# A change to a kernel

A Trainium2 kernel in raw Bass. Each change is traced through the code before it is run; then its result is given, and at the end why.

## The inputs

From the reference program:

~~~python
D_MODEL = 1024
BATCH = 1
SEQ = 1024
DEPTH = 2
DEC_BATCH = 8
DEC_SEQ = 8
PAST_LEN = 4096
PAGE_SIZE = 128
HEAD_DIM = 64
GMLP_HEADS = 8
GMLP_WIDTH = GMLP_HEADS * HEAD_DIM
CHUNK = 128
ATTN_HEADS = 8
KV_HEADS = 2
GQA_GROUP = ATTN_HEADS // KV_HEADS
ATTN_WIDTH = ATTN_HEADS * HEAD_DIM
KV_WIDTH = KV_HEADS * HEAD_DIM
WINDOW = 128
ROPE_THETA = 10000.0
MIX_WIDTH = GMLP_WIDTH + ATTN_WIDTH
IN_WIDTH = 2 * GMLP_WIDTH + ATTN_WIDTH + 2 * KV_WIDTH
D_FF = 2816
CONV_WIDTH = 3
LN_EPS = 1e-5
DEEPNORM_ALPHA = (2.0 * DEPTH) ** 0.25
DEEPNORM_BETA = (8.0 * DEPTH) ** -0.25
NEG_INF = -1e30
kernel_name = "hybrid_gmlp_swa_sink_convffn_deepnorm_step"
_drawn_inputs = setup_inputs
def setup_inputs(seed: int = 0) -> dict:
    key = jax.random.key(seed)
    ks = jax.random.split(key, 24)
    def nrm(k, shape, scale):
        return jax.random.normal(k, shape, jnp.float32) * scale
    return {
        "x_prompt": nrm(ks[0], (BATCH, SEQ, D_MODEL), 1.0),
        "x_sample": nrm(ks[1], (DEC_BATCH, DEC_SEQ, D_MODEL), 1.0),
        "cache_swa_k": nrm(ks[2], (DEPTH, DEC_BATCH, WINDOW, KV_HEADS, HEAD_DIM), 1.0),
        "cache_swa_v": nrm(ks[3], (DEPTH, DEC_BATCH, WINDOW, KV_HEADS, HEAD_DIM), 1.0),
        "cache_conv": nrm(ks[4], (DEPTH, DEC_BATCH, CONV_WIDTH - 1, 2 * D_FF), 1.0),
        "w_in": nrm(ks[5], (DEPTH, D_MODEL, IN_WIDTH), D_MODEL ** -0.5),
        "gmlp_ln_g": 1.0 + nrm(ks[6], (DEPTH, GMLP_HEADS, HEAD_DIM), 0.02),
        "gmlp_ln_b": nrm(ks[7], (DEPTH, GMLP_HEADS, HEAD_DIM), 0.02),
        "w_spatial": nrm(ks[8], (DEPTH, GMLP_HEADS, CHUNK, CHUNK), 0.5 * CHUNK ** -0.5),
        "b_spatial": 1.0 + nrm(ks[9], (DEPTH, GMLP_HEADS, CHUNK), 0.02),
        "attn_sinks": nrm(ks[10], (DEPTH, ATTN_HEADS), 0.5),
        "w_out": nrm(ks[11], (DEPTH, MIX_WIDTH, D_MODEL), MIX_WIDTH ** -0.5 * DEEPNORM_BETA),
        "ln1_g": 1.0 + nrm(ks[12], (DEPTH, D_MODEL), 0.02),
        "ln1_b": nrm(ks[13], (DEPTH, D_MODEL), 0.02),
        "w_up": nrm(ks[14], (DEPTH, D_MODEL, 2 * D_FF), D_MODEL ** -0.5),
        "conv_w": nrm(ks[15], (DEPTH, CONV_WIDTH, 2 * D_FF), CONV_WIDTH ** -0.5),
        "conv_b": nrm(ks[16], (DEPTH, 2 * D_FF), 0.02),
        "w_down": nrm(ks[17], (DEPTH, D_FF, D_MODEL), D_FF ** -0.5 * DEEPNORM_BETA),
        "ln2_g": 1.0 + nrm(ks[18], (DEPTH, D_MODEL), 0.02),
        "ln2_b": nrm(ks[19], (DEPTH, D_MODEL), 0.02),
    }
def setup_inputs(seed=0):
    import zlib
    import numpy as np
    out = dict(_drawn_inputs(seed))
    spreads = {}
    factors = {'gmlp_ln_g': 2.733,
     'gmlp_ln_b': 2.867,
     'b_spatial': 8.0,
     'attn_sinks': 8.0,
     'conv_b': 6.132}
    for name, (base, spread) in spreads.items():
        noise = np.random.default_rng([zlib.crc32(name.encode()), seed]).standard_normal(out[name].shape)
        drawn = base * np.exp(spread * noise) if base else spread * noise
        out[name] = __import__('jax').numpy.asarray(drawn.astype(out[name].dtype))
    for name, factor in factors.items():
        out[name] = (out[name] * factor).astype(out[name].dtype)
    return out
~~~

## The kernel

This version passes the check below. Parts that the changes do not touch are left out, as marked.

~~~python
from contextlib import ExitStack
import numpy as np
import concourse.bass as bass
from concourse import mybir
F32 = mybir.dt.float32
F32R = mybir.dt.float32r
ACT = mybir.ActivationFunctionType
ALU = mybir.AluOpType
AX = mybir.AxisListType
P = 128
D, SEQ, DEPTH, DB, DS = 1024, 1024, 2, 8, 8
HD, HEADS, KV, WINDOW, PAST = 64, 8, 2, 128, 4096
DFF = 2816
NS = DB * DS
T = SEQ + NS
KD = D // P
HK = KD // 2
NB = SEQ // P
HT = SEQ // 2
HS = NS // 2
HW_ = HT + HS
CH = [(0, 384), (384, 768), (768, T)]
INT = 14
NZ = 10
FT = DFF // P
UPT = 2 * FT
ORDER = [0, 1, 2, 3, 4, 5, 10, 11, 12, 13, 6, 7, 8, 9]
T_ZV, T_K, T_V, T_ZU, T_Q = 0, 4, 5, 6, 10
# ... lines 29 to 31 left out
SCALE = HD ** -0.5
NEG = -1e30
XS = 4
# ... lines 35 to 45 left out
C0 = HS - 2
SA = HS + SEQ
# ... lines 48 to 53 stand in the diff
def tokens(t):
    return P if t < NB else NS
# ... lines 56 to 58 left out
        at = 1 if b == 0 else GM_V * (b - 1) + 5
    elif step == GM_V:
        at = GM_V * (b + 1) + (0 if last else 1)
    elif step <= 4 or last:
        at = GM_V * b + step
    else:
        at = GM_V * b + step + 1
# ... lines 66 to 103 left out
def trunk(nc, x_prompt, x_sample, cache_k, cache_v, cache_conv, w_in, gmlp_g, gmlp_b, w_spatial,
# ... lines 105 to 108 left out
    with ctx:
        base = 16512
        cursor = [base]
        def at(name, shape, off, dt=F32):
            return nc.alloc_sbuf_tensor_at(name, shape, dt, offset=off)
# ... lines 114 to 118 left out
        def new(name, shape, dt=F32):
            off = cursor[0]
            cursor[0] += size(shape)
            return at(name, shape, off, dt)
        par = new("par", [P, UPT, 20])
        lnp = new("lnp", [P, 4 * KD])
        lnraw = new("lnraw", [P, P])
# ... lines 126 to 132 stand in the diff
        nsink = new("nsink", [P, HEADS])
        sinkp = new("sinkp", [P, 1])
        nsinkp = new("nsinkp", [P, 1])
        zero2 = new("zero2", [P, 2])
        gst = new("gst", [P, 3, HEADS])
        ast = new("ast", [P, 6, HEADS])
        sst = new("sst", [P, 6, 4])
# ... lines 140 to 149 left out
        f_off = x_off + 2 * KD * T * 4
        h_off = f_off + 37888
        e_off = h_off + 14336
        end = nc.sbuf_usable_end
# ... lines 154 to 169 left out
        hT = at("hT", [P, INT, T], h_off)
# ... lines 171 to 178 left out
        a_off = f_off + 18432
# ... lines 180 to 185 left out
        rows = at("rows", [32, UPT * P], f_off + 14336)
        xin = [at(f"xin{i}", [P, D], f_off + 4096 * i) for i in range(XS)]
        wsraw = at("wsraw", [P, HEADS, P], h_off + 13 * 4352)
        Sb = at("Sb", [P, HEADS, 2 * P], f_off)
        pTb = at("pTb", [P, 2, HEADS, P], f_off + 8192)
# ... lines 191 to 202 stand in the diff
        btf = at("btf", [P, 40, HW_], x_off)
        ba = at("ba", [P, 16, HW_], f_off + 17408, F32R)
        assert f_off + 17408 + 16 * HW_ * 4 <= e_off
        rzc = [at("rzc0", [P, D], e_off), at("rzc1", [P, D], e_off + 4096), at("rzc2", [P, D], mask_off)]
        u_off = e_off + 3 * 4096
        gu = [at(f"gu{i}", [P, 2, UWX], u_off + 9152 * i) for i in range(2)]
# ... lines 209 to 216 stand in the diff
        gain = [at(f"gain{i}", [P, D], u_off + 4096 * i) for i in range(4)]
        rzd = [at(f"rzd{i}", [P, D], u_off + 16384 + 4096 * i) for i in range(3)]
        z_scr = nc.dram_tensor("z_scr", [T, D], F32, kind="Internal").ap()
        y_scr = nc.dram_tensor("y_scr", [T, D], F32, kind="Internal").ap()
        a_scr = nc.dram_tensor("a_scr", [FT, P, CV], F32, kind="Internal").ap()
        ps = ctx.enter_context(nc.psum_tensor("ps", [P, 8, 512], F32))
        S = {}
        for n in ("id_landed const_landed x_landed0 x_landed1 x_landed2 x_landed3 x_tr x_hi x_lo par_landed cs_landed bd_landed bd_zero par_tr "
                  "par_ev wt_tr wt_ev wt_ok wa_landed0 wa_landed1 w_hi w_lo in_done in_ev zu_ev zu_gelu gated "
                  "g_dve g_pe g_act gv_out k_sw k_rot q_sw0 q_sw1 q_rot a_sm a_max a_m a_neg a_vr a_exp a_den a_rd a_nrm "
                  "a_ptev a_oev pe_vtr pe_s pe_tr pe_pv kv_tr kv_ev kv_out kvc_landed s_pe s_dve s_act s_out c_out pad_ok "
                  "m_hi m_lo wc_landed0 wc_landed1 wc_landed2 wc_landed3 c_hused c_used c_done rz_landed0 rz_landed1 rz_landed2 "
# ... lines 229 to 235 stand in the diff
            if count > 0:
                eng.wait_ge(S[name], count)
# ... lines 238 to 268 left out
        def block_of(f, b):
            s0 = (2 + 2 * f) % 4
            which, k0 = {B_11: (0, 0), B_12: (0, HK), B_S2: (0, 0), B_S1: (1, 0), B_22: (1, HK), B_S3: (1, HK), B_S4: (0, HK)}[b]
# ... lines 272 to 296 left out
        def _(sp):
            sp.dma_start(ident[:], c_ident).then_inc(S["id_landed"], 16)
            def pair_in(l, j):
# ... lines 300 to 304 left out
                dst, sm = wraw[j % 2], S[f"wa_landed{j % 2}"]
# ... lines 306 to 343 left out
            def act_cols(l, d):
# ... lines 345 to 350 left out
                c0 = 384 * g
                c1 = c0 + 384 if g < 2 else CV
                sp.dma_start(araw[d % 4][:, 0:c1 - c0], a_scr[k, :, c0:c1]).then_inc(S[f"ar_landed{d % 4}"], 16)
            def x_rows(l, t):
                i, n = slot_of(0, t), CORD.index(t)
                if l == 0:
                    src = x_prompt[0, rows_of(t), :] if t < NB else x_sample.rearrange("b t d -> (b t) d")
                else:
                    sp.wait_ge(S[f"y_out{t % 3}"], 16 * (l * 3 - 3 + t // 3 + 1))
                    src = y_scr[rows_of(t), :]
                if n >= 3:
# ... lines 362 to 368 stand in the diff
                sp.wait_ge(S["ln_z"], c_n(l, t) + 1)
                sp.dma_start(z_scr[rows_of(t), :], rzc[i][0:tokens(t), :]).then_inc(S[f"z_out{i}"], 16)
            def z_back(l, t):
                if t >= 3:
                    sp.wait_ge(S[f"y_out{t % 3}"], 16 * (l * 3 + t // 3))
                    if l < DEPTH - 1:
                        sp.wait_ge(S["x_tr"], (l + 1) * NTOK + t - 2)
                n = CORD.index(t)
                sp.wait_ge(S[f"z_out{n % 3}"], 16 * (l * 3 + n // 3 + 1))
# ... lines 378 to 384 stand in the diff
            def y_rows(l, t):
                sp.wait_ge(S["ln_y"], l * NTOK + t + 1)
                if l < DEPTH - 1:
                    dst = y_scr[rows_of(t), :]
                else:
# ... lines 390 to 402 stand in the diff
            for b in range(NB + 1):
                if b >= XS:
                    sp.wait_ge(S["x_tr"], b - XS + 1)
                src = x_prompt[0, rows_of(b), :] if b < NB else x_sample.rearrange("b t d -> (b t) d")
                if b == 1:
                    pair_in(0, 0)
                sp.dma_start(xin[b % XS][0:tokens(b), :], src).then_inc(S[f"x_landed{b % XS}"], 16)
            def body(l):
# ... lines 411 to 416 left out
                for dst, src in ((mask[:], c_mask), (smask[:], c_smask), (selS[0:HEADS, :], c_sel)):
                    sp.dma_start(dst, src).then_inc(S["const_landed"], 16)
# ... lines 419 to 427 left out
                for half in range(2):
                    src = b_spatial[l].rearrange("(j r) t -> r j t", r=2)[half]
                    sp.dma_start(bT[64 * half:64 * half + 64, :, :], src.partition_broadcast(64)).then_inc(pl, 16)
# ... lines 431 to 446 left out
                for qd in range(4):
                    o = 32 * (qd ^ 1)
                    sp.dma_start(swk[32 * qd:32 * qd + 32, :], hT[o:o + 32, T_K, :]).then_inc(S["k_sw"], 16)
                pair_in(l, 5)
                sp.wait_ge(S["g_dve"], gm_at(l * (NB + 1), NB, 9))
                sp.dma_start(o_gv[l].rearrange("b t h d -> (b t) (h d)"), cb[0:NS, :]).then_inc(S["gv_out"], 16)
                pair_in(l, 6)
                def swap_q(b):
                    if b >= 2:
                        sp.wait_ge(S["q_rot"], 3 * (l * NB + b - 2) + 3)
                    for qd in range(4):
                        o = 32 * (qd ^ 1)
                        sp.dma_start(swq[b % 2][32 * qd:32 * qd + 32, :, 0:tokens(b)],
                                     hT[o:o + 32, T_Q:T_Q + 4, rows_of(b)]).then_inc(S[f"q_sw{b % 2}"], 16)
# ... lines 461 to 477 left out
                sp.dma_start(kraw[:], cache_k[l].rearrange("b s k d -> s b (k d)")).then_inc(S["kvc_landed"], 16)
                sp.dma_start(vc[:], cache_v[l].rearrange("b s k d -> s b (k d)")).then_inc(S["kvc_landed"], 16)
                out_row(l, 4)
                sp.wait_ge(S["kv_ev"], l + 1)
                sp.dma_start(o_kp[l, 0].rearrange("s k d -> s (k d)"), ktok[:]).then_inc(S["kv_out"], 16)
# ... lines 483 to 489 stand in the diff
                                     kvs[8 * b:8 * b + 8, 128 * n:128 * n + 128]).then_inc(S["s_out"], 16)
# ... lines 491 to 508 left out
                for f in range(FT):
                    if f >= 1 and f + 1 < FT:
                        up_cols(l, f + 1)
                    if f == FT - 1:
                        for d in range(4):
                            down_row(l, d)
                        for d in range(4):
# ... lines 516 to 534 stand in the diff
                        z_back(l, 3 * g + k - 14)
                if l < DEPTH - 1:
# ... lines 537 to 541 left out
            for q in range(3):
                sp.wait_ge(S[f"y_out{q}"], 16 * 3 * DEPTH)
                sp.wait_ge(S[f"z_out{q}"], 16 * 3 * DEPTH)
            sp.wait_ge(S["gv_out"], 16 * DEPTH)
# ... lines 546 to 552 stand in the diff
            pool.memset(epsT[:], EPS).then_inc(S["pad_ok"], 1)
# ... lines 554 to 564 left out
            def rotate(l, b):
# ... lines 566 to 576 left out
                pool.tensor_tensor(swq[p][:], swq[p][:], sinT[:, cols].unsqueeze(1).to_broadcast([P, 4, P]), ALU.mult).then_inc(S["q_rot"], 1)
                pool.wait_ge(S["q_rot"], 3 * n + 2)
                pool.tensor_tensor(qr[p][:], qr[p][:], swq[p][:], ALU.add).then_inc(S["q_rot"], 1)
# ... lines 580 to 659 left out
        def _(act):
# ... lines 661 to 681 left out
            def x_hi(l, t):
                act.wait_ge(S["x_tr"], l * NTOK + t + 1)
                src = x_bank(l, t).rearrange("p b (k t) -> p b k t", t=P)[:, :, :, 0:tokens(t)]
                act.activation(xh[:, :, rows_of(t)].rearrange("p (b k) t -> p b k t", b=2), src, ACT.Copy).then_inc(S["x_hi"], 1)
# ... lines 686 to 715 left out
            def operand_hi(l, t, part):
                if part == 0:
# ... lines 718 to 724 stand in the diff
                    act.wait_ge(S["c_done"], l * NTOK + 6)
# ... lines 726 to 733 left out
                elif part == 0:
                    act.activation(ba[:, 0:8, 0:HS], mix[:, :, SEQ:SEQ + HS], ACT.Copy).then_inc(S["xo_hi"], 1)
# ... lines 736 to 740 left out
                else:
                    act.activation(bt[:, 0:4, HT:HW_], mix[:, HK:KD, SEQ + HS:T], ACT.Copy).then_inc(S["xo_hi"], 1)
# ... lines 743 to 763 left out
            def snap(l, f):
                n = l * FT + f
# ... lines 766 to 772 stand in the diff
                area = x[:, :, SA:UW].rearrange("p w (b t) -> p w b t", t=2 + DS)
                act.wait_ge(S["u_c21"], n + 1)
                act.wait_ge(S["u_c12"], n + 1)
                act.activation(area[:, :, DB // 2:DB, 2:2 + DS], x[:, :, SA:SA + HS].rearrange("p w (b t) -> p w b t", t=DS), ACT.Copy)\
# ... lines 777 to 782 left out
                act.activation(x[:, :, C0:HS], zero2[:].unsqueeze(1).to_broadcast([P, 2, 2]), ACT.Copy).then_inc(S["up_in"], 1)
            def tap_gate(l, f):
                n = l * FT + f
                act.wait_ge(S["up_in"], n + 1)
# ... lines 787 to 822 left out
            def body(l):
# ... lines 824 to 879 left out
                for b in range(NB):
# ... lines 881 to 892 left out
                    for hf in range(2):
                        for sl in range(2):
                            k = 4 * n + 2 * hf + sl
                            act.wait_ge(S["pe_tr"], k + 1)
                            src = ps[:, 4 + sl, :].rearrange("p (k c) -> p k c", k=2)
                            dst = pTb[:, sl, :, :].rearrange("p (k f j) q -> p k f (j q)", k=2, f=2)[:, :, hf, :]
                            act.activation(dst, src, ACT.Copy).then_inc(S["a_ptev"], 1)
# ... lines 900 to 905 left out
                for g in range(3):
                    for kk in range(KD):
# ... lines 908 to 915 stand in the diff
                        else:
# ... lines 917 to 936 left out
                        c = KD * g + kk
# ... lines 938 to 944 stand in the diff
                t0, t1, t2 = C3[2]
# ... lines 946 to 1009 left out
        def _(dve):
            def x_lo(l, t):
                dve.wait_ge(S["x_hi"], l * NTOK + t + 1)
                src = x_bank(l, t).rearrange("p b (k t) -> p b k t", t=P)[:, :, :, 0:tokens(t)]
                dst, hi = (x[:, :, rows_of(t)].rearrange("p (b k) t -> p b k t", b=2) for x in (xl, xh))
                dve.tensor_tensor(dst, src, hi.bitcast(F32), ALU.subtract).then_inc(S["x_lo"], 1)
            def m_lo(l, op):
                k0, k1, t0, t1 = M_OPS[op]
                dve.wait_ge(S["m_hi"], len(M_OPS) * l + op + 1)
                dve.tensor_tensor(m_part(op, 1), mix[:, k0:k1, P * t0:P * t0 + tokens(t0) * (t1 - t0)],
                                  m_part(op, 0).bitcast(F32), ALU.subtract).then_inc(S["m_lo"], 1)
# ... lines 1021 to 1095 left out
            def operand_lo(l, t, part):
                dve.wait_ge(S["xo_hi"], xo_n(l, t, part))
                if t < HK:
                    cols = slice(HS + P * t, HS + P * t + P)
                    dst, src, hi = ba[:, 8:16, cols], mix[:, :, rows_of(t)], ba[:, 0:8, cols]
                elif t < NB and part < 2:
                    cols, q = first_cols(t), 8 * part
                    dst, src, hi = bt[:, 24 + q:32 + q, cols], btf[:, 24 + q:32 + q, cols], bt[:, 4 + q:12 + q, cols]
                elif t < NB:
                    cols = slice(P * (t - HK), P * (t - HK) + P)
                    dst, src, hi = bt[:, 20:24, cols], mix[:, HK:KD, rows_of(t)], bt[:, 0:4, cols]
                elif part == 0:
                    dst, src, hi = ba[:, 8:16, 0:HS], mix[:, :, SEQ:SEQ + HS], ba[:, 0:8, 0:HS]
                elif part == 1:
# ... lines 1110 to 1112 left out
                    dst, src, hi = bt[:, 24:40, cols], btf[:, 24:40, cols], bt[:, 4:20, cols]
                else:
                    dst, src, hi = bt[:, 20:24, HT:HW_], mix[:, HK:KD, SEQ + HS:T], bt[:, 0:4, HT:HW_]
# ... lines 1116 to 1134 left out
            def joined(l, f, out):
# ... lines 1136 to 1145 left out
                elif out == "v":
                    dve.wait_ge(S["u_u2"], n + 1)
                    dve.tensor_tensor(g2, u1, done(B_S1), ALU.add).then_inc(S["u_v"], 1)
                elif out == "u3":
                    dve.wait_ge(S["u_v"], n + 1)
                    dve.tensor_tensor(u1, u1, done(B_S3), ALU.add).then_inc(S["u_u3"], 1)
                elif out == "c22":
                    dve.wait_ge(S["u_v"], n + 1)
                    dve.tensor_tensor(u2, g2, done(B_S3), ALU.add).then_inc(S["u_c22"], 1)
                elif out == "c21":
                    dve.wait_ge(S["u_u3"], n + 1)
                    dve.tensor_tensor(u1, u1, done(B_22), ALU.add).then_inc(S["u_c21"], 1)
                else:
                    dve.wait_ge(S["u_c22"], n + 1)
                    dve.tensor_tensor(g2, g2, done(B_S4), ALU.add).then_inc(S["u_c12"], 1)
# ... lines 1161 to 1168 left out
            def conv_up(l, f):
# ... lines 1170 to 1174 left out
                dve.scalar_tensor_tensor(out=hu[:], in0=x[:, C0 + 2:C0 + 2 + CV], scalar=par[:, FT + f, 18:19], in1=hu[:], op0=ALU.mult, op1=ALU.add)\
                    .then_inc(S["cv_u"], 1)
            def product(l, f):
                n = l * FT + f
# ... lines 1179 to 1190 stand in the diff
                dve.wait_ge(S["d_hi"], l * DNU + d + 1)
                s = dn_slot(d)
# ... lines 1193 to 1204 left out
            def body(l):
# ... lines 1206 to 1215 left out
                dve.tensor_scalar(nsink[:], sinkb[:], -1.0, None, ALU.mult).then_inc(S["par_ev"], 1)
# ... lines 1217 to 1294 left out
                def softmax_in(b, hf):
# ... lines 1296 to 1305 left out
                    dve.scalar_tensor_tensor(out=ast[:, 1, hs], in0=ast[:, 0, hs], scalar=-1.0, in1=nsink[:, hs],
                                             op0=ALU.mult, op1=ALU.min).then_inc(S["a_m"], 1)
                    dve.wait_ge(S["a_m"], k + 1)
                    dve.tensor_tensor(ast[:, 2, hs], ast[:, 1, hs], sinkb[:, hs], ALU.add).then_inc(S["a_neg"], 1)
                def softmax_out(b, hf):
                    k, hs = 2 * (l * NB + b) + hf, slice(4 * hf, 4 * hf + 4)
                    dve.wait_ge(S["a_exp"], k + 1)
                    dve.tensor_tensor(ast[:, 5, hs], ast[:, 3, hs], ast[:, 4, hs], ALU.add).then_inc(S["a_den"], 1)
# ... lines 1314 to 1318 left out
                def gate(pair):
# ... lines 1320 to 1322 left out
                    dve.tensor_tensor(zu, zu, hT[:, T_ZV + 2 * pair:T_ZV + 2 * pair + 2, :], ALU.mult).then_inc(S["gated"], 1)
# ... lines 1324 to 1334 left out
                m_lo(l, 0)
                dve.wait_ge(S["kv_tr"], l + 1)
                dve.tensor_copy(ktok[:], ps[:, 7, P:2 * P]).then_inc(S["kv_ev"], 1)
# ... lines 1338 to 1354 stand in the diff
                    e = dve.tensor_tensor(qs[:, j], q_in, cosT[:, SEQ:T].rearrange("p (b t) -> p b t", t=DS), ALU.mult)
# ... lines 1356 to 1391 stand in the diff
                    joined_rz(l, 0, t1)
# ... lines 1393 to 1410 left out
                for f in range(FT):
# ... lines 1412 to 1426 left out
                        block_lo(l, f + 1, B_S1)
# ... lines 1428 to 1434 stand in the diff
                        act_lo(l, 1)
# ... lines 1436 to 1443 left out
                for d in range(DNU):
# ... lines 1445 to 1453 left out
                    elif d == 1:
# ... lines 1455 to 1461 stand in the diff
                        scaled(l, 1, 3 * g - 3 + k)
# ... lines 1463 to 1465 left out
                    if g and l < DEPTH - 1 and k in X_TURN:
# ... lines 1467 to 1476 left out
        def _(pe):
# ... lines 1478 to 1484 left out
            def turn_x(l, t):
                q, bank = tokens(t), x_bank(l, t)
                if l == 0:
                    pe.wait_ge(S[f"x_landed{t % XS}"], 16 * (t // XS + 1))
                    src = xin[t % XS]
                    if t >= 2:
                        pe.wait_ge(S["x_lo"], t - 1)
                else:
# ... lines 1493 to 1496 left out
                    src = rzd[t % 3]
# ... lines 1498 to 1515 left out
            def body(l):
# ... lines 1517 to 1650 left out
                pe.transpose(ps[:, 7, P:2 * P], hT[:, T_K, rows_of(NB - 1)], ident[:]).then_inc(S["kv_tr"], 1)
                sp_ = S["s_pe"]
                def samp_turn():
# ... lines 1654 to 1702 stand in the diff
                def out_lo(c):
                    pe.wait_ge(S["w_lo"], l * WIO + INT + c + 1)
                    return rl[c % 2]
                def out_part(g, i, kk, low, right, start=False, stop=False):
# ... lines 1707 to 1713 left out
                for g in range(3):
                    for kk in range(KD - 2):
                        right = out_hi(KD * g + kk)
                        for i in range(3):
                            if kk == 0 and g:
                                pe.wait_ge(S["ln_r"], ln_n(l, 0, C3[g - 1][i]) + 1)
                            if g == 0 and i == 0 and kk in (0, HK):
                                pe.wait_ge(S["m_lo"], len(M_OPS) * l + 1 + kk // HK)
                            elif g == 1 and kk == 0:
                                pe.wait_ge(S["m_lo"], len(M_OPS) * l + (3, 4, 6)[i])
                            elif g == 2 and kk == 0 and i == 0:
                                pe.wait_ge(S["m_lo"], len(M_OPS) * l + 5)
# ... lines 1726 to 1729 left out
                        right = out_lo(KD * g + kk)
# ... lines 1731 to 1738 left out
                    for i in range(3):
# ... lines 1740 to 1745 left out
                                out_part(g, i, kk, 0, out_lo(KD * g + kk)).then_inc(S["c_used"], 1)
# ... lines 1747 to 1754 stand in the diff
                t1, t2, t3, t4 = ([(bt[:, 4 + 4 * i + k, :], bt[:, 24 + 4 * i + k, :]) for k in range(HK)] for i in range(4))
                def times(f, b, right):
                    pe.wait_ge(S["u_lop" if on_pool(f, b) else "u_lov"], lo_n(l, f, b))
                    out = up_ps(f, b)
                    for k in range(HK):
                        lh_, ll_ = bh[b][:, k, :], bl[b][:, k, :]
                        rh_, rl_ = right[k]
                        for m, (lhs, rhs) in enumerate(((lh_, rh_), (lh_, rl_), (ll_, rh_))):
                            for n in range(2):
# ... lines 1764 to 1775 stand in the diff
                    if f == 0:
# ... lines 1777 to 1787 left out
                    if f == 0:
                        turn_z(l, C3[2][1])
                        turn_z(l, C3[2][2])
# ... lines 1791 to 1797 stand in the diff
                    times(f, B_S1, t1)
# ... lines 1799 to 1818 left out
                for g in range(3):
                    for k in range(FT - 2):
                        unit = down_unit(FT * g + k)
                        for i in (1, 2, 0) if g == 0 and k == 0 else range(3):
                            if k == 0 and g:
                                pe.wait_ge(S["ln_r"], ln_n(l, 1, 3 * g - 3 + i) + 1)
                            elif k == 0:
# ... lines 1826 to 1833 stand in the diff
                    for i in range(3):
# ... lines 1835 to 1840 left out
def constants():
# ... lines 1842 to 1847 left out
    sinT = np.concatenate([-sin, sin] * 2, axis=0).astype(np.float32)
    q, k = np.arange(P)[:, None], np.arange(P)[None, :]
    prev = np.where(k > q, 0.0, NEG)
    cur = np.where(k <= q, 0.0, NEG)
    none = np.full((P, P), NEG)
# ... lines 1853 to 1859 stand in the diff
    sel = (head[None, :] == np.arange(HEADS)[:, None]).astype(np.float32)
    return dict(c_cos=cosT, c_sin=sinT, c_mask=mask, c_smask=smask, c_ident=ident, c_sel=sel)
_INS = ["x_prompt", "x_sample", "cache_swa_k", "cache_swa_v", "cache_conv", "w_in", "gmlp_ln_g", "gmlp_ln_b", "w_spatial",
        "b_spatial", "attn_sinks", "w_out", "ln1_g", "ln1_b", "w_up", "conv_w", "conv_b", "w_down", "ln2_g", "ln2_b"]
_OUTS = [(1, SEQ, D), (DB, DS, D), (DEPTH, 1, WINDOW, KV, HD), (DEPTH, 1, WINDOW, KV, HD), (DEPTH, 1, 2, 2 * DFF),
# ... lines 1865 to 1882 left out
~~~

## The check

Each version is built for the chip and then run in the instruction-level simulator with its race detector on. The run must end, and the outputs must be finite and agree with the reference within bounds. A version can fail by a data race, a semaphore race, a deadlock, NaN or inf, wrong values, a read of memory that it has not written, or a refusal by the build. The simulator fills memory that was never written with NaN and refuses most reads of bytes that still belong to an earlier tile. The race detector takes semaphore waits and drains, with what follows from them, as order. Queue order serves between TensorE's matmuls and transposes, except in the row-tile case below; on another engine it does not order a compute instruction's write after an earlier compute instruction's read, whatever the distance. It also counts as data races, when nothing orders them, two engines on one PSUM bank and 32-partition quadrant, reads included; two matmuls from different row tiles of one tiling mode into one bank and quadrant; and two Pool instructions in which different Q7 cores both read or both write the same 16 partitions, the cores being counted from each operand's start partition. A wait on an engine's compute instruction covers its earlier compute instructions. Most reads of SBUF or PSUM bytes last written under another tensor's name are refused, padding included.

## Change 1, to the kernel above

~~~diff
--- before.py
+++ after.py
@@ -48,6 +48,8 @@
 UW = SA + DB * (2 + DS)
 CV = UW - 2 - C0
 UWX = UW + 8
+RB = 6
+NRB = (FT + RB - 1) // RB
 B_11, B_12, B_S2, B_S1, B_S3, B_22, B_S4 = range(7)
 SPLIT = [B_11, B_12, B_S2, B_S1, B_22, B_S3, B_S4]
 SUMS = [B_S1, B_S2, B_S4, B_S3]
@@ -126,7 +128,7 @@
         ident = new("ident", [P, P])
         mask_off = cursor[0]
         mask = new("mask", [P, 3, 2 * P])
-        smask = new("smask", [P, P + DS])
+        smask = new("smask", [P, P + 4 * NS])
         selS = new("selS", [P, P])
         sink8 = new("sink8", [P, 1])
         sinkb = new("sinkb", [P, HEADS])
@@ -191,12 +193,11 @@
         kvs = at("kvs", [NS, 2 * P], a_off + 12800)
         ktok = at("ktok", [P, P], a_off + 8704)
         kraw = at("kraw", [P, DB, P], f_off)
-        kcT = at("kcT", [P, DB, P + DS], f_off + 4096)
-        vc = at("vc", [P, DB, P], f_off + 8448)
-        Ss = at("Ss", [P, 4, P + DS], f_off + 12544)
-        pTs = at("pTs", [P, 4, P], f_off + 14720)
-        pTn = at("pTn", [DS, 4, P], f_off + 16768)
-        vnew = [at("vnew0", [DS, 4, P], a_off + 16896), at("vnew1", [DS, 4, P], a_off + 4352)]
+        kcT = at("kcT", [P, DB, P + NS], f_off + 4096)
+        vc = at("vc", [P, DB, P], f_off + 10240)
+        Ss = at("Ss", [P, 4, P + NS], f_off + 14336)
+        pTs = at("pTs", [P, 4, P], a_off + 16896)
+        pTn = at("pTn", [NS, 4, P], a_off + 4352)
         mix = hT[:, MIX:MIX + KD, :]
         mrow = at("mrow", [P, 32, HW_], x_off, F32R)
         bt = at("bt", [P, 40, HW_], x_off, F32R)
@@ -209,8 +210,9 @@
         s1t = at("s1t", [P, HW_], e_off + 9600)
         hg = [at(f"hg{i}", [P, CV], u_off + 18304 + 4416 * i) for i in range(2)]
         hu = at("hu", [P, CV], u_off + 27136)
-        rowst = at("rowst", [90, 4, P], u_off + 31552)
-        assert u_off + 31552 + 2048 <= end, (u_off + 31552 + 2048, end)
+        rcol = at("rcol", [P, 2, 18 * RB], u_off + 31552)
+        rowst = [at(f"rowst{i}", [18 * RB, 2, P], u_off + 32416 + 1024 * i) for i in range(2)]
+        assert u_off + 32416 + 2048 <= end, (u_off + 32416 + 2048, end)
         araw = [at(f"araw{i}", [P, 384], f_off + 17408 + 1536 * i) for i in range(4)]
         ah = [at(f"ah{i}", [P, 384], f_off + 23552 + 1536 * i, F32R) for i in range(3)]
         al = [at(f"al{i}", [P, 384], f_off + 28160 + 1536 * i, F32R) for i in range(3)]
@@ -229,7 +231,7 @@
                   "ln_r ln_s ln_bn ln_ag ln_sd ln_rs ln_nm ln_z z_tr xf_ev xf_dv z_out0 z_out1 z_out2 t_sum xo_hi xo_lo "
                   "wu_landed0 wu_landed1 u_hi u_lop u_lov u_sum u_p snap_g up_mv up_in "
                   "u_u2 u_c11 u_u3 u_v u_c22 u_c21 u_c12 tap_g tap_u cv_g1 cv_g cv_u1 cv_u gelu prod a_out0 a_out1 "
-                  "rows_pe rows_ev rows_out wd_landed0 wd_landed1 wd_landed2 wd_landed3 ar_landed0 ar_landed1 ar_landed2 ar_landed3 "
+                  "rows_cp rows_pe rows_ev rows_out wd_landed0 wd_landed1 wd_landed2 wd_landed3 ar_landed0 ar_landed1 ar_landed2 ar_landed3 "
                   "d_hi d_lo a_hi a_lo d_used d_done gain_landed xp1 xp ln_y1 ln_y y_out0 y_out1 y_out2").split():
             S[n] = ctx.enter_context(nc.semaphore(n))
         def after(eng, name, count):
@@ -362,7 +364,7 @@
                     sp.wait_ge(S["z_tr"], l * NTOK + n - 2)
                     sp.wait_ge(S[f"z_out{i}"], 16 * (l * 3 + n // 3))
                 elif i == 2:
-                    sp.wait_ge(S["s_dve"], 18 * l + 10)
+                    sp.wait_ge(S["s_dve"], 16 * l + 8)
                 sp.dma_start(rzc[i][0:tokens(t), :], src).then_inc(S[f"rz_landed{i}"], 16)
             def z_rows(l, t):
                 i = slot_of(0, t)
@@ -378,7 +380,7 @@
                 sp.dma_start(rzd[t % 3][0:tokens(t), :], z_scr[rows_of(t), :]).then_inc(S[f"rz_landed{t % 3}"], 16)
             def gains(l, n):
                 if n == 0:
-                    sp.wait_ge(S["rows_out"], 96 * (FT // 2) * (l + 1))
+                    sp.wait_ge(S["rows_cp"], FT * (l + 1))
                     for q in range(2):
                         sp.wait_ge(S[f"a_out{q}"], 16 * (FT // 2) * (l + 1))
                 sp.dma_start(gain[n][:], (ln1_g, ln1_b, ln2_g, ln2_b)[n][l].partition_broadcast(P)).then_inc(S["gain_landed"], 16)
@@ -390,13 +392,13 @@
                     dst = y_prompt[0, rows_of(t), :] if t < NB else y_sample.rearrange("b t d -> (b t) d")
                 sp.dma_start(dst, rzd[t % 3][0:tokens(t), :]).then_inc(S[f"y_out{t % 3}"], 16)
             def conv_rows(l, i):
-                sp.wait_ge(S["rows_ev"], l * FT + 2 * i + 2)
-                for n in range(2):
-                    c0 = DFF * n + 256 * i
-                    src = rowst[:, 2 * n:2 * n + 2, :].rearrange("r j p -> r (j p)")
-                    sp.dma_start(o_cp[l, 0, :, c0:c0 + 256], src[0:2]).then_inc(S["rows_out"], 16)
-                    for r in range(2):
-                        sp.dma_start(o_cs[l, :, r, c0:c0 + 256], src[10 + r:90:10]).then_inc(S["rows_out"], 16)
+                sp.wait_ge(S["rows_ev"], l * NRB + i + 1)
+                n = min(RB, FT - RB * i)
+                for m in range(18):
+                    b, r = m // 2 - 1, m % 2
+                    out = o_cp[l, 0, r] if b < 0 else o_cs[l, b, r]
+                    out = out.rearrange("(w f c) -> f w c", w=2, c=P)[RB * i:RB * i + n]
+                    sp.dma_start(out, rowst[i % 2][RB * m:RB * m + n]).then_inc(S["rows_out"], 16)
             def act_rows(l, f):
                 sp.wait_ge(S["prod"], l * FT + f + 1)
                 sp.dma_start(a_scr[f], hg[f % 2][:]).then_inc(S[f"a_out{f % 2}"], 16)
@@ -483,7 +485,7 @@
                 sp.dma_start(o_vp[l, 0].rearrange("s k d -> s (k d)"), vring[:, (NB - 1) % 2, :]).then_inc(S["kv_out"], 16)
                 out_row(l, 5)
                 out_row(l, 6)
-                sp.wait_ge(S["s_dve"], l * 18 + 7)
+                sp.wait_ge(S["s_dve"], l * 16 + 2)
                 for n, o in enumerate((o_ks, o_vs)):
                     for b in range(DB):
                         sp.dma_start(o[l, b, WINDOW - DS:WINDOW].rearrange("s k d -> s (k d)"),
@@ -516,19 +518,20 @@
                             act_cols(l, d)
                     if f >= 1:
                         act_rows(l, f - 1)
-                    if f >= 2 and f % 2 == 0:
-                        conv_rows(l, f // 2 - 1)
+                    if f >= RB + 2 and f % RB == 2:
+                        conv_rows(l, f // RB - 1)
                 for d in range(4, DNU):
                     g, k = divmod(d, FT)
                     down_row(l, d)
                     act_cols(l, d)
                     if d == 6:
                         act_rows(l, FT - 1)
-                        conv_rows(l, FT // 2 - 1)
                     elif 8 <= d < 12:
                         gains(l, d - 8)
                     elif 12 <= d < 15:
                         z_back(l, d - 12)
+                    elif d == 15:
+                        conv_rows(l, NRB - 1)
                     if g and 6 <= k < 9:
                         y_rows(l, 3 * (g - 1) + k - 6)
                     if g and 14 <= k < 17:
@@ -546,7 +549,7 @@
             sp.wait_ge(S["kv_out"], 32 * DEPTH)
             sp.wait_ge(S["c_out"], 32 * DEPTH)
             sp.wait_ge(S["s_out"], 256 * DEPTH)
-            sp.wait_ge(S["rows_out"], 96 * (FT // 2) * DEPTH)
+            sp.wait_ge(S["rows_out"], 16 * 18 * NRB * DEPTH)
         @block.gpsimd
         def _(pool):
             pool.memset(zero2[:], 0.0)
@@ -718,7 +721,7 @@
                     act.wait_ge(S["xf_ev"], c_n(l, t) + 1)
                     act.wait_ge(S["xf_dv"], c_n(l, t) + 1)
                 if t == 0:
-                    act.wait_ge(S["s_pe"], 6 * (l + 1))
+                    act.wait_ge(S["s_pe"], 5 * (l + 1))
                     act.wait_ge(S["s_out"], 256 * (l + 1))
                     act.wait_ge(S["kv_out"], 32 * (l + 1))
                 elif t == HK and part == 0:
@@ -766,7 +769,7 @@
                 act.wait_ge(S["u_p"], 7 * n + B_11 + 1)
                 if f >= 2:
                     act.wait_ge(S["cv_u"], n - 1)
-                    act.wait_ge(S["rows_pe"], n - 1)
+                    act.wait_ge(S["rows_cp"], n - 1)
                 act.activation(first(f), up_ps(f, B_11), ACT.Copy).then_inc(S["snap_g"], 1)
             def moves(l, f):
                 x, n = gu[f % 2], l * FT + f
@@ -908,8 +911,8 @@
                         if g == 0:
                             if kk < 3:
                                 m_hi(l, 2 + kk)
-                            elif kk == 5:
-                                act.wait_ge(S["s_dve"], l * 18 + 13)
+                            elif kk == 4:
+                                act.wait_ge(S["s_dve"], l * 16 + 11)
                                 for u in range(4):
                                     act.activation(Ss[:, u, :], Ss[:, u, :], ACT.Exp, bias=sst[:, 1, u:u + 1], accum_out=sst[:, 3, u:u + 1])
                                 act.activation(sst[:, 4, :], sst[:, 2, :], ACT.Exp).then_inc(S["s_act"], 1)
@@ -938,7 +941,7 @@
                         if c + 2 < OUTU:
                             hi_out(l, c + 2)
                         if g == 0 and kk == 7:
-                            act.wait_ge(S["s_pe"], 6 * l + 6)
+                            act.wait_ge(S["s_pe"], 5 * l + 5)
                             act.activation(hT[:, T_Q:T_Q + 4, SEQ:T], ps[:, 6, 0:4 * NS].rearrange("p (j q) -> p j q", q=NS), ACT.Copy)\
                                 .then_inc(S["s_act"], 1)
                             m_hi(l, 5)
@@ -1179,12 +1182,19 @@
                 dve.wait_ge(S["gelu"], n + 1)
                 dve.wait_ge(S["cv_u"], n + 1)
                 dve.tensor_tensor(hg[f % 2][:], hg[f % 2][:], hu[:], ALU.mult).then_inc(S["prod"], 1)
-            def rows_evac(l, f):
-                dve.wait_ge(S["rows_pe"], l * FT + f + 1)
-                if f % 2 == 0:
-                    after(dve, "rows_out", 96 * (l * (FT // 2) + f // 2))
-                dve.tensor_copy(rowst[:].rearrange("p (n q) t -> p n q t", q=2)[:, :, f % 2, :],
-                                ps[0:90, 6 + f % 2, 0:2 * P].rearrange("p (n t) -> p n t", t=P)).then_inc(S["rows_ev"], 1)
+            def rows_copy(l, f):
+                n, i = l * FT + f, l * NRB + f // RB
+                dve.wait_ge(S["up_in"], n + 1)
+                if f % RB == 0:
+                    after(dve, "rows_pe", i)
+                dst = rcol[:].rearrange("p w (m f) -> p w m f", f=RB)[:, :, :, f % RB].rearrange("p w (i r) -> p w i r", r=2)
+                src = gu[f % 2][:, :, UWX - 90:UWX].rearrange("p w (i t) -> p w i t", t=10)[:, :, :, 0:2]
+                dve.tensor_copy(dst, src).then_inc(S["rows_cp"], 1)
+            def rows_evac(l, i):
+                n = l * NRB + i
+                dve.wait_ge(S["rows_pe"], n + 1)
+                after(dve, "rows_out", 16 * 18 * (n - 1))
+                dve.tensor_copy(rowst[i % 2][:], ps[0:18 * RB, 6 + i % 2, 0:2 * P].rearrange("p (w t) -> p w t", t=P)).then_inc(S["rows_ev"], 1)
             def down_lo(l, d):
                 if d >= DNU:
                     return
@@ -1338,17 +1348,16 @@
                 gate(1)
                 sd = S["s_dve"]
                 dve.wait_ge(S["pe_pv"], (l + 1) * NB)
-                dve.tensor_copy(kcT[:, :, P:P + DS], hT[:, T_K, SEQ:T].rearrange("p (b t) -> p b t", t=DS)).then_inc(sd, 1)
-                dve.wait_ge(S["s_pe"], 6 * l + 1)
+                dve.tensor_copy(kcT[:, :, P:P + NS], hT[:, T_K, SEQ:T].unsqueeze(1).to_broadcast([P, DB, NS])).then_inc(sd, 1)
+                dve.wait_ge(S["s_pe"], 5 * l + 1)
                 dve.wait_ge(S["q_rot"], 3 * (l + 1) * NB)
                 dve.tensor_copy(kvs[:], ps[0:NS, 6, 0:2 * P]).then_inc(sd, 1)
-                dve.tensor_copy(vnew[0][:], ps[0:DS, 7, :].rearrange("p (j d) -> p j d", d=P)).then_inc(sd, 1)
                 m_lo(l, 1)
                 qs = qr[0][:, 0:2, :].rearrange("p a c -> p (a c)").rearrange("p (b j t) -> p j b t", j=4, t=DS)
                 def seqs(x):
                     return x.rearrange("p j (b t) -> p j b t", t=DS)
                 def s_after(k):
-                    dve.wait_ge(S["s_dve"], 18 * l + k)
+                    dve.wait_ge(S["s_dve"], 16 * l + k)
                 dve.wait_ge(S["q_sw0"], (l * 5 + 5) * 64)
                 for j in range(4):
                     q_in = hT[:, T_Q + j, SEQ:T].rearrange("p (b t) -> p b t", t=DS)
@@ -1356,36 +1365,36 @@
                 e.then_inc(sd, 1)
                 dve.tensor_tensor(swq[0][:, :, 0:NS], swq[0][:, :, 0:NS], sinT[:, SEQ:T].unsqueeze(1).to_broadcast([P, 4, NS]), ALU.mult)\
                     .then_inc(sd, 1)
-                s_after(5)
+                s_after(4)
                 dve.tensor_tensor(qs, qs, seqs(swq[0][:, :, 0:NS]), ALU.add).then_inc(sd, 1)
-                dve.wait_ge(S["s_pe"], 6 * l + 2)
-                dve.tensor_copy(vnew[1][:], ps[0:DS, 6, :].rearrange("p (j d) -> p j d", d=P)).then_inc(sd, 1)
-                dve.tensor_copy(kcT[:, 0:4, 0:P], ps[:, 7, :].rearrange("p (j s) -> p j s", s=P)).then_inc(sd, 1)
+                dve.wait_ge(S["s_pe"], 5 * l + 2)
+                dve.tensor_copy(kcT[:, :, 0:P], ps[:, 6:8, :].rearrange("p b (j s) -> p (b j) s", s=P)).then_inc(sd, 1)
                 m_lo(l, 2)
                 m_lo(l, 3)
-                dve.wait_ge(S["s_pe"], 6 * l + 3)
-                dve.tensor_copy(kcT[:, 4:8, 0:P], ps[:, 6, :].rearrange("p (j s) -> p j s", s=P)).then_inc(sd, 1)
-                m_lo(l, 4)
-                dve.wait_ge(S["s_pe"], 6 * l + 4)
-                src = ps[:, 6:8, :].rearrange("p b (g k) -> p (b g) k", k=256)[:, :, 0:P + DS]
-                dve.scalar_tensor_tensor(out=Ss[:], in0=src, scalar=SCALE, in1=smask[:].unsqueeze(1).to_broadcast([P, 4, P + DS]),
+                dve.wait_ge(S["s_pe"], 5 * l + 3)
+                src = ps[:, 6:8, :].rearrange("p b (g k) -> p (b g) k", k=256)
+                dve.scalar_tensor_tensor(out=Ss[:, :, 0:P], in0=src[:, :, 0:P], scalar=SCALE, in1=smask[:, 0:P].unsqueeze(1).to_broadcast([P, 4, P]),
                                          op0=ALU.mult, op1=ALU.add).then_inc(sd, 1)
-                s_after(10)
+                dve.scalar_tensor_tensor(out=Ss[:, :, P:P + NS], in0=src[:, :, P:P + NS], scalar=SCALE,
+                                         in1=smask[:, P:P + 4 * NS].rearrange("p (g k) -> p g k", k=NS),
+                                         op0=ALU.mult, op1=ALU.add).then_inc(sd, 1)
+                s_after(8)
                 dve.tensor_reduce(out=sst[:, 0, :], in_=Ss[:], op=ALU.max, axis=AX.X).then_inc(sd, 1)
-                s_after(11)
+                s_after(9)
                 dve.scalar_tensor_tensor(out=sst[:, 1, :], in0=sst[:, 0, :], scalar=-1.0, in1=nsinkp[:].to_broadcast([P, 4]),
                                          op0=ALU.mult, op1=ALU.min).then_inc(sd, 1)
-                s_after(12)
+                s_after(10)
                 dve.tensor_tensor(sst[:, 2, :], sst[:, 1, :], sinkp[:].to_broadcast([P, 4]), ALU.add).then_inc(sd, 1)
+                m_lo(l, 4)
                 dve.wait_ge(S["s_act"], 2 * l + 1)
                 dve.tensor_tensor(sst[:, 5, :], sst[:, 3, :], sst[:, 4, :], ALU.add).then_inc(sd, 1)
-                s_after(14)
+                s_after(12)
                 dve.reciprocal(sst[:, 5, :], sst[:, 5, :]).then_inc(sd, 1)
-                s_after(15)
-                dve.tensor_tensor(Ss[:], Ss[:], sst[:, 5, :].unsqueeze(2).to_broadcast([P, 4, P + DS]), ALU.mult).then_inc(sd, 1)
-                dve.wait_ge(S["s_pe"], 6 * l + 5)
+                s_after(13)
+                dve.tensor_tensor(Ss[:], Ss[:], sst[:, 5, :].unsqueeze(2).to_broadcast([P, 4, P + NS]), ALU.mult).then_inc(sd, 1)
+                dve.wait_ge(S["s_pe"], 5 * l + 4)
                 dve.tensor_copy(pTs[:], ps[:, 6, :].rearrange("p (g q) -> p g q", q=P)).then_inc(sd, 1)
-                dve.tensor_copy(pTn[:], ps[0:DS, 7, :].rearrange("p (g q) -> p g q", q=P)).then_inc(sd, 1)
+                dve.tensor_copy(pTn[:], ps[0:NS, 7, :].rearrange("p (g q) -> p g q", q=P)).then_inc(sd, 1)
                 for g in range(3):
                     t0, t1, t2 = C3[g]
                     summed(l, 0, t0)
@@ -1428,7 +1437,9 @@
                     else:
                         act_lo(l, 0)
                     if f:
-                        rows_evac(l, f - 1)
+                        rows_copy(l, f - 1)
+                    if f >= RB and f % RB == 1:
+                        rows_evac(l, f // RB - 1)
                     joined(l, f, "u3")
                     joined(l, f, "c22")
                     if last:
@@ -1455,7 +1466,9 @@
                         conv_up(l, FT - 1)
                     elif d == 2:
                         product(l, FT - 1)
-                        rows_evac(l, FT - 1)
+                        rows_copy(l, FT - 1)
+                    elif d == 6:
+                        rows_evac(l, NRB - 1)
                     if k == FT - 1:
                         moments(l, 1, 3 * g + 2)
                     if g and k < 3:
@@ -1654,49 +1667,44 @@
                     pe.wait_ge(S["kv_ev"], l + 1)
                     pe.wait_ge(S["a_oev"], (l + 1) * NB)
                     pe.transpose(ps[0:NS, 6, 0:P], hT[:, T_K, SEQ:T], ident[:])
-                    pe.transpose(ps[0:NS, 6, P:2 * P], hT[:, T_V, SEQ:T], ident[:])
-                    for b in range(4):
-                        e = pe.transpose(ps[0:DS, 7, P * b:P * b + P], hT[:, T_V, SEQ + DS * b:SEQ + DS * b + DS], ident[:])
+                    e = pe.transpose(ps[0:NS, 6, P:2 * P], hT[:, T_V, SEQ:T], ident[:])
                     e.then_inc(sp_, 1)
                 def samp_turn2():
                     pe.wait_ge(S["kvc_landed"], 32 * (l + 1))
-                    pe.wait_ge(S["s_dve"], 18 * l + 3)
-                    for b in range(4, DB):
-                        pe.transpose(ps[0:DS, 6, P * (b - 4):P * (b - 4) + P], hT[:, T_V, SEQ + DS * b:SEQ + DS * b + DS], ident[:])
-                    for b in range(4):
-                        e = pe.transpose(ps[:, 7, P * b:P * b + P], kraw[:, b, :], ident[:])
-                    e.then_inc(sp_, 1)
-                def samp_keys():
-                    pe.wait_ge(S["s_dve"], 18 * l + 7)
-                    for b in range(4, DB):
-                        e = pe.transpose(ps[:, 6, P * (b - 4):P * (b - 4) + P], kraw[:, b, :], ident[:])
+                    pe.wait_ge(S["s_dve"], 16 * l + 2)
+                    for b in range(DB):
+                        e = pe.transpose(ps[:, 6 + b // 4, P * (b % 4):P * (b % 4) + P], kraw[:, b, :], ident[:])
                     e.then_inc(sp_, 1)
                 def samp_scores():
-                    pe.wait_ge(S["s_dve"], 18 * l + 9)
+                    pe.wait_ge(S["s_dve"], 16 * l + 6)
                     for g in range(4):
                         for u in range(4):
                             b, kv = 2 * g + u // 2, u % 2
                             o = 64 * kv
-                            e = nc.tensor.matmul(ps[32 * u:32 * u + 32, 6 + g // 2, 256 * (g % 2):256 * (g % 2) + P + DS],
+                            e = nc.tensor.matmul(ps[32 * u:32 * u + 32, 6 + g // 2, 256 * (g % 2):256 * (g % 2) + P + NS],
                                                  qr[0][o:o + 64, b // 4, 32 * (b % 4):32 * (b % 4) + 32], kcT[o:o + 64, b, :], start=True, stop=True)
                     e.then_inc(sp_, 1)
                 def samp_turned():
-                    pe.wait_ge(S["s_dve"], 18 * l + 16)
+                    pe.wait_ge(S["s_dve"], 16 * l + 14)
                     for g in range(4):
                         pe.transpose(ps[:, 6, P * g:P * g + P], Ss[:, g, 0:P], ident[:])
-                        e = pe.transpose(ps[0:DS, 7, P * g:P * g + P], Ss[:, g, P:P + DS], ident[:])
+                        e = pe.transpose(ps[0:NS, 7, P * g:P * g + P], Ss[:, g, P:P + NS], ident[:])
                     e.then_inc(sp_, 1)
                 def samp_values():
-                    pe.wait_ge(S["s_dve"], 18 * l + 18)
+                    pe.wait_ge(S["s_dve"], 16 * l + 16)
                     o6 = ps[:, 6, 0:4 * NS].rearrange("p (j q) -> p j q", q=NS)
+                    for kv in range(KV):
+                        o = 64 * kv
+                        out = o6[o:o + 64].rearrange("p j (b t) -> p b j t", t=DS)
+                        right = pTn[:].rearrange("p g (u v n) -> p (g u) v n", u=2, v=KV)[:, :, kv, :].rearrange("p b (j t) -> p b j t", t=DS)
+                        nc.tensor.matmul(out, kvs[:, P + o:P + o + 64], right, start=True, stop=False)
                     for b in range(DB):
                         for kv in range(KV):
                             o, u = 64 * kv, 2 * (b % 2) + kv
-                            out = o6[o:o + 64, :, DS * b:DS * b + DS]
-                            nc.tensor.matmul(out, vc[:, b, o:o + 64], pTs[:, b // 2, 32 * u:32 * u + 32], start=True, stop=False)
-                            e = nc.tensor.matmul(out, vnew[b // 4][:, b % 4, o:o + 64], pTn[:, b // 2, 32 * u:32 * u + 32], start=False, stop=True)
+                            e = nc.tensor.matmul(o6[o:o + 64, :, DS * b:DS * b + DS], vc[:, b, o:o + 64], pTs[:, b // 2, 32 * u:32 * u + 32],
+                                                 start=False, stop=(b == DB - 1))
                     e.then_inc(sp_, 1)
-                samp = {0: samp_turn, 1: samp_turn2, 2: samp_keys, 3: samp_scores, 5: samp_turned}
+                samp = {0: samp_turn, 1: samp_turn2, 2: samp_scores, 4: samp_turned, 5: samp_values}
                 def out_hi(c):
                     pe.wait_ge(S["w_hi"], l * WIO + INT + c + 1)
                     return rh[c % 2]
@@ -1747,8 +1755,6 @@
                         if i < 2:
                             out_part(g, i, KD - 2, 0, out_lo(KD * g + KD - 2))
                         out_part(g, i, KD - 1, 0, out_lo(KD * g + KD - 1), stop=True).then_inc(S["c_done"], 1)
-                        if g == 0 and i == 0:
-                            samp_values()
                 b11 = [(ba[:, k, :], ba[:, 8 + k, :]) for k in range(HK)]
                 b21 = [(ba[:, HK + k, :], ba[:, 12 + k, :]) for k in range(HK)]
                 b22 = [(bt[:, k, :], bt[:, 20 + k, :]) for k in range(HK)]
@@ -1764,12 +1770,12 @@
                                 e = nc.tensor.matmul(out[:, n, :], lhs, rhs[:, HW_ // 2 * n:HW_ // 2 * n + HW_ // 2],
                                                      start=(k == 0 and m == 0), stop=(k == HK - 1 and m == 2))
                     e.then_inc(S["u_p"], 1)
-                def rows_turn(f):
-                    n = l * FT + f
-                    pe.wait_ge(S["up_in"], n + 1)
+                def rows_turn(i):
+                    n = l * NRB + i
+                    pe.wait_ge(S["rows_cp"], l * FT + min(RB * i + RB, FT))
                     after(pe, "rows_ev", n - 1)
                     for which in range(2):
-                        e = pe.transpose(ps[0:90, 6 + f % 2, P * which:P * which + P], gu[f % 2][:, which, UWX - 90:UWX], ident[:])
+                        e = pe.transpose(ps[0:18 * RB, 6 + i % 2, P * which:P * which + P], rcol[:, which, :], ident[:])
                     e.then_inc(S["rows_pe"], 1)
                 for f in range(FT):
                     n = l * FT + f
@@ -1791,7 +1797,8 @@
                         pe.wait_ge(S["ln_r"], ln_n(l, 0, C3[2][2]) + 1)
                         pe.wait_ge(S["xo_lo"], xo_n(l, C3[2][2], 0))
                     else:
-                        rows_turn(f - 1)
+                        if f >= RB and f % RB == 1:
+                            rows_turn(f // RB - 1)
                         pe.wait_ge(S["u_c12"], n)
                     times(f, B_S2, t2)
                     pe.wait_ge(S["snap_g"], n + 1)
@@ -1826,8 +1833,8 @@
                                 pe.wait_ge(S[("u_c12", "u_c22", "u_c21")[i]], (l + 1) * FT)
                             e = down_six(g, i, k, unit)
                         e.then_inc(S["d_used"], 1)
-                        if g == 0 and k == 1:
-                            rows_turn(FT - 1)
+                        if g == 0 and k == 4:
+                            rows_turn(NRB - 1)
                         if g and l < DEPTH - 1 and k in X_TURN:
                             turn_x(l + 1, 3 * g - 3 + X_TURN.index(k))
                     units = [down_unit(FT * g + FT - 2), down_unit(FT * g + FT - 1)]
@@ -1853,7 +1860,8 @@
     mask = np.stack([np.concatenate([cur, prev], 1), np.concatenate([prev, cur], 1), np.concatenate([cur, none], 1)],
                     axis=1).astype(np.float32)
     t = np.arange(P)[:, None] % DS
-    smask = np.concatenate([np.where(k > t, 0.0, NEG), np.where(np.arange(DS)[None, :] <= t, 0.0, NEG)], axis=1).astype(np.float32)
+    own = [np.where((k[:, :NS] // DS == 2 * g + np.arange(P)[:, None] // 64) & (k[:, :NS] % DS <= t), 0.0, NEG) for g in range(4)]
+    smask = np.concatenate([np.where(k > t, 0.0, NEG)] + own, axis=1).astype(np.float32)
     ident = np.eye(P, dtype=np.float32)
     row = np.arange(P)
     head = 4 * ((row // 32) % 2) + (row % 32) // 8
~~~

### Trace

1. Hunks in order.
- Constants: RB=6, NRB=(22+5)//6=4.
- smask grows from 136 to 384 columns.
- kcT [P,8,192], vc moved, Ss [P,4,192], pTs and pTn moved, vnew gone.
- rcol [P,2,108] and two rowst [108,2,P] tiles replace one rowst.
- New semaphore rows_cp.
- SP: thresholds s_dve 8 and 2; gains waits on rows_cp; conv_rows works per block of six with 18 DMAs, at f=8, 14, 20 and d=15; end total 288·NRB·DEPTH.
- ACT: thresholds s_pe 5, rows_cp, s_dve 11, exp at kk 4.
- DVE: rows_copy, rows_evac per block, the sample chain with 16 increments.
- PE: samp functions, rows_turn per block, banks 6 and 7.
- constants(): per-group own mask.

2. Space. rcol takes 2·108·4=864 bytes, 31552+864=32416, and the two rowst tiles end at 34464. hu ends at 27136+4416=31552, so there is no overlap. hT already reaches u_off+34304, so the footprint rises by 160 plus 992 from smask. The lines that fix x_off are left out, so no total can be formed.

3. Sample buffers. kcT: 4096+6144=10240. vc: to 14336. Ss: +3072=17408, exactly where ba begins. pTs: f_off+35328 to 37376, below h_off at 37888. pTn: a_off+4352, 2048 bytes, now 64 partitions. kcT, vc and Ss cover Sb and pTb bytes. DVE's `dve.wait_ge(S["pe_pv"], (l + 1) * NB)` precedes its writes. The waits before the vc DMA, and the owners of some a_off bytes, are left out.

4. Does every s_dve threshold still match? kcT tail 1, kvs 2, cos 3, sin 4, add 5, kcT 6, Ss 7 and 8, max 9, min 10, sink 11, denominator 12, reciprocal 13, scale 14, pTs 15, pTn 16. samp_turn2 waits 2, scores wait 6, turned 14, values 16. ACT waits 11, with bias sst[:,1] from 10 and sst[:,2] from 11. rzc2 waits 8, after both smask reads. kvs output waits 2. All match. s_pe is turn 1, turn2 2, scores 3, turned 4, values 5, as used by DVE and ACT.

5. Can PE and ACT lock at kk=4? PE's samp_turned needs s_dve 14, hence ACT's exp at kk 4, hence s_dve 11, hence scores at PE kk 2. DVE's m_lo 2 and 3 before 11 need m_hi ops issued by ACT at kk 0 and 1. m_lo(4) needs the kk 2 op. None of these needs PE past kk 4, so the chain is acyclic on the printed lines. samp_values at kk 5 needs only DVE copies that follow samp_turned.

6. Sample values. kvs is [64, 256], pTn [64,4,128]; `p g (u v n) -> p (g u) v n` gives b=2g+u, kv=v, n=j·8+t. The output view is [64,8,4,8], 256 columns in bank 6. The start=True matmul for kv 0 covers quadrants 0 and 1, that for kv 1 quadrants 2 and 3. By the Trainium skill on PSUM, first_mm clears bits only on the quadrants written, so the second does not disturb the first. The vc matmuls then use start=False over columns already set, so they add. Operands start at row 0, so no different row start arises.

7. Own mask. Partition p of group g belongs to batch 2g+p//64; the mask admits k//8 equal to that and k%8<=t. Other batches get NEG and exp yields 0, so summing all 64 tokens is right. Scores fill columns 0:192 of each 256, and the two stt reads stay inside. The kcT copy merges strides 512 and 128 correctly.

8. rzc2 spans 4096 bytes from mask_off: mask 3072 plus 1024 of smask. SP waits s_dve 16l+8 before loading it. Layer 1's smask reload is on the same SP queue after that wait. Closed.

9. rows_copy. Source columns start at 1144-90=1054; groups of 10, first two: 1054,1055 and 1064+10b, 1065+10b. Destination m=2i+r at column 6m+f%6. `up_in` n+1 guards the read. The gu slot's reuse is guarded by ACT's `rows_cp` n-1, meaning copies through f-2. For f=6, `after(dve, "rows_pe", 1)` makes rcol's overwrite follow turn 0. The last block has four fresh columns; columns 4 and 5 hold older rcol data, already written and never sent (n=4).

10. rows_turn and deadlock. PE at f=7 waits rows_cp 6, given by DVE at f=6 (copy of 5). DVE at f=7 copies 6 after rows_pe 1, then evacuates block 0. PE turns 0, 1, 2 at f=7, 13, 19 and 3 at d=4, waiting rows_cp 22 from DVE d=2. No cycle is visible. Banks alternate 6, 7 with `after(pe, "rows_ev", n - 1)`, covering the evacuation of block n-2. The output view `(w f c) -> f w c` gives [n,2,128], equal to the rowst slice.

11. gains. gain tiles lie at u_off to +16384, over gu. `rows_cp` FT(l+1) covers the last gu read by rows_copy, and rcol and rowst are beyond them. Dropping rows_out there is harmless to those bytes.

12. rowst reuse. Does the wait in rows_evac prove that the DMAs out of the slot ended? `after(dve, "rows_out", 16 * 18 * (n - 1))`. For n=0 and n=1 the count is at most 0, so no wait is emitted. For n=2 (DVE f=19) it is 288, meant to say that block 0 has left rowst[0]. Block 0's 18 DMAs are issued by SP at f=8, block 1's 18 at f=14, all incrementing the one semaphore rows_out.

13. Is block 1's issue ordered after block 0's completion? conv_rows(1) waits only `rows_ev` >= 2. The evacuation behind that is n=1, which had no rows_out wait. SP's other printed waits in between (prod) concern other buffers. So block 1's increments of rows_out are not ordered after block 0's. Their 288 increments can make up the 288 that DVE waits for, in place of block 0's. The Trainium skill on DMA warns of such sharing: two DMAs in flight on one semaphore let a later one's engine completions fill the count, and completion is not FIFO per issuing engine.

14. Does the old form have the same gap? It waited 96·(l·11+f//2), the total of everything issued before the next pair could be issued, so no other increments could meet it. The new wait asks for one block fewer than may have been issued. The same holds for n=3 (576, with block 2 issued at f=20 before DVE's d=6), and in layer 1. The per-slot semaphores elsewhere, `a_out{f % 2}` and `z_out{i}`, avoid this. rows_out has none.

15. Weighing. The sample rewrite, masks, counts and bank order close. The fault is the rows_out wait at block 2 of layer 0: different increments can meet its 288. Values would probably be right in timing, since block 0's DMAs are old by then, but this wait does not prove the ordering. The forecast is a semaphore race on rows_out.

Verdict before the run: it fails with a semaphore race (chance of passing: 12 in 100).

### Result

The version failed with a semaphore race.

~~~text
SemaphoreRace: DVE (I-8220) waits for semaphore $220 rows_out >= 288, which can be met by SP (I-466) (incremented it to 16), SP (I-467) (incremented it to 32), SP (I-468) (incremented it to 48), SP (I-469) (incremented it to 64), SP (I-470) (incremented it to 80), SP (I-471) (incremented it to 96), SP (I-472) (incremented it to 112), SP (I-473) (incremented it to 128), SP (I-474) (incremented it to 144), SP (I-475) (incremented it to 160), SP (I-476) (incremented it to 176), SP (I-477) (incremented it to 192), SP (I-478) (incremented it to 208), SP (I-479) (incremented it to 224), SP (I-480) (incremented it to 240), SP (I-481) (incremented it to 256), SP (I-482) (incremented it to 272), SP (I-483) (incremented it to 288) and also by SP (I-515) (incremented it to 304), SP (I-516) (incremented it to 320), SP (I-517) (incremented it to 336), SP (I-518) (incremented it to 352), SP (I-519) (i
~~~

## Trying a fix

Steps 12 and 13 found it: I-8220 is block 2's evacuation wait, I-466 to I-483 block 0's DMAs, I-515 onward block 1's; the message is cut. Each slot needs its own count. Step 11 overlooked `wsraw`, likely reloaded over `rowst`, so SP must also drain both slots per layer.

~~~diff
--- before.py
+++ after.py
@@ -232,5 +232,5 @@
                   "wu_landed0 wu_landed1 u_hi u_lop u_lov u_sum u_p snap_g up_mv up_in "
                   "u_u2 u_c11 u_u3 u_v u_c22 u_c21 u_c12 tap_g tap_u cv_g1 cv_g cv_u1 cv_u gelu prod a_out0 a_out1 "
-                  "rows_cp rows_pe rows_ev rows_out wd_landed0 wd_landed1 wd_landed2 wd_landed3 ar_landed0 ar_landed1 ar_landed2 ar_landed3 "
+                  "rows_cp rows_pe rows_ev rows_out0 rows_out1 wd_landed0 wd_landed1 wd_landed2 wd_landed3 ar_landed0 ar_landed1 ar_landed2 ar_landed3 "
                   "d_hi d_lo a_hi a_lo d_used d_done gain_landed xp1 xp ln_y1 ln_y y_out0 y_out1 y_out2").split():
             S[n] = ctx.enter_context(nc.semaphore(n))
@@ -399,5 +399,5 @@
                     out = o_cp[l, 0, r] if b < 0 else o_cs[l, b, r]
                     out = out.rearrange("(w f c) -> f w c", w=2, c=P)[RB * i:RB * i + n]
-                    sp.dma_start(out, rowst[i % 2][RB * m:RB * m + n]).then_inc(S["rows_out"], 16)
+                    sp.dma_start(out, rowst[i % 2][RB * m:RB * m + n]).then_inc(S[f"rows_out{i % 2}"], 16)
             def act_rows(l, f):
                 sp.wait_ge(S["prod"], l * FT + f + 1)
@@ -537,4 +537,6 @@
                     if g and 14 <= k < 17:
                         z_back(l, 3 * g + k - 14)
+                for q in range(2):
+                    sp.wait_ge(S[f"rows_out{q}"], 16 * 18 * (NRB // 2) * (l + 1))
                 if l < DEPTH - 1:
                     pair_in(l + 1, 0)
@@ -550,5 +552,6 @@
             sp.wait_ge(S["c_out"], 32 * DEPTH)
             sp.wait_ge(S["s_out"], 256 * DEPTH)
-            sp.wait_ge(S["rows_out"], 16 * 18 * NRB * DEPTH)
+            for q in range(2):
+                sp.wait_ge(S[f"rows_out{q}"], 16 * 18 * (NRB // 2) * DEPTH)
         @block.gpsimd
         def _(pool):
@@ -1194,5 +1197,5 @@
                 n = l * NRB + i
                 dve.wait_ge(S["rows_pe"], n + 1)
-                after(dve, "rows_out", 16 * 18 * (n - 1))
+                after(dve, f"rows_out{i % 2}", 16 * 18 * (n // 2))
                 dve.tensor_copy(rowst[i % 2][:], ps[0:18 * RB, 6 + i % 2, 0:2 * P].rearrange("p (w t) -> p w t", t=P)).then_inc(S["rows_ev"], 1)
             def down_lo(l, d):
~~~

A slot's next DMAs start only after `rows_ev` from the evacuation that waited, so no later increment can meet its count: 288 for block 2 or 3, 576 at layer 1's start. NRB is 4, so each slot carries two blocks per layer. The layer-end wait restores the order that `gains` lost and closes no cycle. One semaphore more should fit. The remaining risk is in the sample buffers, whose neighbours stand in left-out lines. Chance of passing: 80 in 100.

The patched version passed the check.

The run confirms the per-slot counts: the semaphore race is gone and the check passes, though not on a chip. It does not confirm the layer-end wait. By the printed offsets `wsraw` and the last row of `hT` each cover `rowst[0]` and part of `rowst[1]`, but "SP must also drain both slots" guesses at left-out lines. The wait adds order whose need is unproven.

## Why change 1 failed

For a wait for at least a count of DMA increments, an increment that it did not count is safe only when ordered after the wait or after the increments that it counted. Block 1's are ordered after neither. The message shows this, and the Trainium skill's DMA page warns against two DMAs in flight sharing a semaphore. Before the change the wait asked for all that could have been issued.

The trace in hindsight. The forecast of the first run was right, and steps 12 and 13, which decided it, hold. Step 8 closed layer 1's `smask` reload on "the same SP queue after that wait"; that orders the issue only. The reload must also follow the last reads of `rzc[2]`: the printed waits of `z_back` on `z_out2`, which SP passes earlier, show this for the stores, while other reads of the slot stand in left-out lines. Step 11 cleared the dropped `rows_out` wait for the gain bytes alone and did not ask what else the wait had ordered. Steps 2 and 3 also rested partly on left-out lines. The patched version keeps the sample rewrite, space, masks and PE order unchanged, so the simulator settles those doubts for the check, not for the chip.

To carry over. When a wait for at least a count of DMA increments leaves out some increments of its semaphore, check that each of those is ordered after the wait or after the increments that it counts; otherwise it can help meet the count. For alternating buffers, one cure is a semaphore per buffer, waited to the total of that buffer's earlier uses, where the buffer's next DMAs are issued only after that wait.
